# A change to a kernel

A Trainium2 kernel in Tile for eight cores. Each change is traced through the code before it is run; then its result is given, and at the end why.

## The inputs

From the reference program:

~~~python
D_MODEL = 1024
BATCH = 1
SEQ = 512
DEPTH = 2
GRID_W = 64
CTX_LEN = 256
N_MIXERS = 2
N_RWKV = (DEPTH + 1) // 2
N_GLA = DEPTH // 2
NORM_EPS = 1e-6
RWKV_HEAD = 64
RWKV_HEADS = D_MODEL // RWKV_HEAD
DECAY_LORA = 64
ICLR_LORA = 64
GATE_LORA = 128
RWKV_GN_EPS = 64e-5
GLA_HEADS = 4
GLA_QK = D_MODEL // 2
GLA_DK = GLA_QK // GLA_HEADS
GLA_DV = D_MODEL // GLA_HEADS
GLA_GATE_RANK = 16
GLA_GATE_NORM = 16.0
GLA_CHUNK = 64
GLA_CONV_CH = 2 * GLA_QK + D_MODEL
GLA_IN = GLA_CONV_CH + D_MODEL + 2 * GLA_GATE_RANK
CONV_K = 3
PEER_HEADS = 8
N_KEYS = 128
N_EXPERTS = N_KEYS * N_KEYS
PEER_QDIM = 256
PEER_TOPK = 16
PEER_BLOCK = 128
kernel_name = "hybrid_rwkv7_gla_peer_dit"
~~~

The reference program's inputs, by name, type and shape, before any split over the cores:

~~~text
x: bfloat16 [1, 512, 1024]
c: bfloat16 [1, 1024]
ctx: bfloat16 [1, 256, 1024]
c_ctx: bfloat16 [1024]
ada_w: bfloat16 [2, 1024, 6144]
ada_b: bfloat16 [2, 6144]
norm_mix: bfloat16 [2, 1024]
norm_ffn: bfloat16 [2, 1024]
rw_mix: bfloat16 [1, 6, 1024]
rw_w_rkv: bfloat16 [1, 3, 1024, 1024]
rw_w0: bfloat16 [1, 2, 1024]
rw_w1: bfloat16 [1, 2, 1024, 64]
rw_w2: bfloat16 [1, 2, 64, 1024]
rw_a0: bfloat16 [1, 2, 1024]
rw_a1: bfloat16 [1, 2, 1024, 64]
rw_a2: bfloat16 [1, 2, 64, 1024]
rw_g1: bfloat16 [1, 1024, 128]
rw_g2: bfloat16 [1, 128, 1024]
rw_k_k: bfloat16 [1, 1024]
rw_k_a: bfloat16 [1, 1024]
rw_r_k: bfloat16 [1, 16, 64]
rw_ln_w: bfloat16 [1, 1024]
rw_ln_b: bfloat16 [1, 1024]
rw_w_o: bfloat16 [1, 1024, 1024]
gla_w_in: bfloat16 [1, 1024, 3104]
gla_conv: bfloat16 [1, 3, 3, 1, 2048]
gla_gk_up: bfloat16 [1, 2, 16, 512]
gla_gk_b: bfloat16 [1, 2, 512]
gla_head_norm: bfloat16 [1, 256]
gla_w_o: bfloat16 [1, 1024, 1024]
peer_wq: bfloat16 [2, 1024, 2048]
peer_keys: bfloat16 [2, 8, 2, 128, 128]
peer_u: bfloat16 [2, 16384, 1024]
peer_v: bfloat16 [2, 16384, 1024]
final_norm: bfloat16 [1024]
~~~

## The kernel

This version passes the check below. Parts that the changes do not touch are left out, as marked.

~~~python
import concourse.bass as bass
import concourse.tile as tile
from concourse import mybir
F = mybir.dt
ACT = mybir.ActivationFunctionType
ALU = mybir.AluOpType
AX = mybir.AxisListType
GRP = [list(range(8))]
ALL8 = ("core_a", "core_b", "hbm")
KB = 1024
def input_shard_spec():
    return {
        "ada_w": (None, None, ALL8),
        "ada_b": (None, ALL8),
        "rw_w2": (None, None, None, ALL8),
        "rw_a2": (None, None, None, ALL8),
        "rw_g2": (None, None, ALL8),
        "rw_w0": (None, None, ALL8),
        "rw_a0": (None, None, ALL8),
        "rw_k_k": (None, ALL8),
        "rw_k_a": (None, ALL8),
        "rw_r_k": (None, ALL8, None),
        "rw_ln_w": (None, ALL8),
# ... lines 24 to 29 stand in the diff
        self.tc, self.nc, self.ins, self.outs = tc, tc.nc, ins, outs
        self.big, self.per, self.psp = big, per, psp
        self.n = 0
        self.cc = 0
    def b(self, name, shape, dt, off):
        self.n += 1
        return self.big.tile(shape, dt, name=f"{name}_{self.n}", offset=int(off * KB))
    def p(self, name, shape, dt):
        self.n += 1
        return self.per.tile(shape, dt, name=f"{name}_{self.n}")
    def ps(self, shape, dt=F.float32):
        self.n += 1
        return self.psp.tile(shape, dt, name=f"ps_{self.n}", tag="ps")
# ... lines 43 to 46 left out
    def gather(self, dst, src, pat):
        tc = self.tc
        with tc.collective(replica_groups=GRP, shared_outs=[dst], sems=1) as cc:
            inc = cc.remote_dma_broadcast_einops(dst, src, remote_sem=cc.sems[0], repeat=pat)
            cc.wait_inc(cc.sems[0], inc, acquire=[dst])
    def a2a(self, dst, src, pat):
        tc = self.tc
        with tc.collective(replica_groups=GRP, shared_outs=[dst], sems=1) as cc:
            inc = cc.remote_dma_broadcast_einops(dst, src, remote_sem=cc.sems[0], rearrange=pat)
            cc.wait_inc(cc.sems[0], inc, acquire=[dst])
# ... lines 57 to 60 left out
        for _ in range(iters):
# ... lines 62 to 68 left out
        ps = self.ps([128, n])
# ... lines 70 to 82 left out
        self.idh = self.p("idh", [128, 128], F.float16)
        v.tensor_copy(self.idh[:], idf[:])
        self.idb = self.p("idb", [128, 128], F.bfloat16)
# ... lines 86 to 88 left out
        self.fi = self.p("fi", [128, 128], F.int32)
        g.iota(self.fi[:], [[1, 128]], base=0, channel_multiplier=0)
        self.ih = self.p("ih", [128, 128], F.float16)
# ... lines 92 to 102 left out
    def vectors(self):
        nc, I = self.nc, self.ins
# ... lines 105 to 123 left out
        pt = self.ps([128, 128], F.bfloat16)
# ... lines 125 to 137 left out
    def ada(self, l, off):
# ... lines 139 to 142 left out
        ps = self.ps([128, 12])
# ... lines 144 to 149 left out
        mod = self.p("mod", [128, 8, 12], F.float32)
        self.gather(mod[:], mine[:].rearrange("p j s -> p (j s)"), "R p f -> S p R f")
        self.mod[l] = mod[:].rearrange("p r (j s) -> p (r j) s", s=2)
    def modAB(self, l, kind, gcol):
        nc = self.nc
        A = self.p("modA", [128, 8, 2], F.float32)
# ... lines 156 to 159 left out
    def load_x(self):
        nc, I = self.nc, self.ins
# ... lines 162 to 171 left out
    def stage_in(self):
        nc, v = self.nc, self.nc.vector
        ps = self.ps([128, 8, 128], F.bfloat16)
# ... lines 175 to 178 left out
        xT = self.xT = self.p("xT", [128, 8, 96], F.float32)
# ... lines 180 to 185 left out
    def project0(self, wts):
        nc, v = self.nc, self.nc.vector
        A, B = self.modAB(0, 0, 16)
        xn = self.xn
        hP = self.b("hP", [128, 8, 100], F.float32, 143)
        for s, (lo, hi) in enumerate(((0, 66), (66, 100))):
# ... lines 192 to 198 left out
        for (o, n, c0) in ((0, 64, 1), (64, 32, 67)):
# ... lines 200 to 210 left out
        ps = self.ps([128, 3, 96])
# ... lines 212 to 221 left out
        src = self.b("rkvs", [128, 8, 3, 96], F.float16, 122.5)
        for q, j in enumerate((0, 2, 3)):
            for half in range(2):
                ps = self.ps([128, 4, 96])
                for s in range(4):
                    S = 4 * half + s
                    for k in range(8):
                        nc.tensor.matmul(ps[:, s, :], lhsT=wts[q][:, k, S * 128:S * 128 + 128], rhs=xj[j][:, k, :], start=k == 0, stop=k == 7)
                nc.scalar.copy(src[:, 4 * half:4 * half + 4, q, :], ps[:])
        rkv = self.rkv = self.b("rkvr", [128, 8, 288], F.float16, 113)
        self.a2a(rkv[:], src[:].rearrange("p s q t -> p s (q t)"), "R p S f -> S p R f")
    def rwkv_masks(self):
        nc, v, g = self.nc, self.nc.vector, self.nc.gpsimd
        pi = self.b("pi", [128, 128], F.int32, 176)
        g.iota(pi[:], [[0, 128]], base=0, channel_multiplier=1)
        self.mk, self.lvl = [], []
        xo = self.b("xo", [128, 128], F.int32, 176.5)
# ... lines 239 to 245 stand in the diff
            self.mk.append(m)
        self.mg = []
        for d in range(2):
            m = self.p(f"mg{d}", [128, 128], F.uint16)
            v.scalar_tensor_tensor(m[:], xo[:], 64.0, self.mk[d][:, 1, :], ALU.is_lt, ALU.mult)
            self.mg.append(m)
        for d in range(2):
            neg = self.b(f"neg{d}", [128, 128], F.float32, 178 + 0.5 * d)
            v.tensor_scalar(neg[:], self.mk[1 - d][:, 0, :], -1.0, None, ALU.mult)
            lv = self.b(f"lvl{d}", [128, 7, 128], F.float16, 16 + 1.75 * d)
            for j in range(7):
                v.scalar_tensor_tensor(ge[:, 0, :], xo[:], float(1 << j), neg[:], ALU.is_ge, ALU.mult)
                v.scalar_tensor_tensor(ge[:, 1, :], xo[:], float(2 << j), neg[:], ALU.is_ge, ALU.mult)
                v.tensor_tensor(ge[:, 0, :], ge[:, 0, :], ge[:, 1, :], ALU.subtract)
                if j:
                    v.tensor_tensor(lv[:, j, :], ge[:, 0, :], self.idf[:], ALU.add)
                else:
                    v.tensor_copy(lv[:, j, :], ge[:, 0, :])
            self.lvl.append(lv)
        self.MKLB = self.b("MKLB", [128, 24, 512], F.float16, 127)
        self.Lm = self.b("Lm", [128, 24, 128], F.float16, 151)
        self.ABD = self.b("ABD", [128, 12, 128], F.float16, 157)
        self.SBD = self.b("SBD", [128, 12, 128], F.float16, 160)
    def rwkv_zero(self):
# ... lines 270 to 276 stand in the diff
        v.memset(self.bd[:], 0.0)
        v.memset(self.bd[0:64, 0:1], 1.0)
# ... lines 279 to 289 stand in the diff
                nc.tensor.transpose(ps[0:12, i, :], bt[:, 3 * q + i, :], self.idf[:])
            v.tensor_copy(self.E[:, 3 * q:3 * q + 3, :], ps[0:12, 0:3, :])
    def rwkv(self):
# ... lines 293 to 301 left out
        R, Kt, V = (self.b(nm, [128, 768], F.float16, 166 + 1.5 * q) for q, nm in enumerate("rkv"))
        for q, t in enumerate((R, Kt, V)):
# ... lines 304 to 309 left out
        ps = self.ps([128, 12])
# ... lines 311 to 315 left out
        pt = self.ps([12, 128])
# ... lines 317 to 330 left out
        half = self.p("half", [128, 4], F.float32)
# ... lines 332 to 338 left out
        for d in range(2):
# ... lines 340 to 392 left out
            for q, srcv in enumerate((qk[:, :, 0, :], ki[:], bi[:])):
                t = self.b(f"u{d}{q}", [128, 6, 128], F.float16, 175 + 1.5 * q if d == 0 else 179.5 + 1.5 * q)
                (g if q == 2 else v).tensor_tensor(t[:], srcv.bitcast(F.float32), esb, ALU.mult)
                outs3.append(t)
            tmd = []
            for q, t in enumerate(outs3):
                pt = self.ps([128, 6, 128], F.float16)
                for i in range(6):
                    nc.tensor.transpose(pt[:, i, :], t[:, i, :], self.idh[:])
                if q == 0:
                    for h in range(2):
                        n0 = h * 12 + d * 6
                        s.copy(KV[:, n0:n0 + 6, 0:64], pt[:, :, h * 64:h * 64 + 64])
                else:
                    m = self.b(f"tm{d}{q}", [128, 6, 128], F.float16, 121 + 3 * d + 1.5 * (q - 1))
                    s.copy(m[:], pt[:])
# ... lines 409 to 414 stand in the diff
                n0 = h * 12 + d * 6
                for i in range(6):
                    ps = self.ps([128, 512])
                    rhs = QK[d][hs, i, :, :].rearrange("p a b -> p (a b)")
# ... lines 419 to 424 stand in the diff
                        nc.tensor.matmul(ps[:, i, :], lhsT=QK[d][hs, 3 * q + i, 0, :], rhs=BI[d][hs, 3 * q + i, :], start=True, stop=True)
                    v.copy_predicated(Lm[:, n0 + 3 * q:n0 + 3 * q + 3, :], self.mk[1 - d][:, 0, :].unsqueeze(1).to_broadcast([128, 3, 128]), ps[:])
        T = self.b("T", [128, 24, 128], F.float16, 64)
        TT = self.b("TT", [128, 24, 128], F.float16, 70)
        X = self.b("X", [128, 24, 128], F.float16, 76)
        bc = lambda ap, n: ap.unsqueeze(1).to_broadcast([128, n, 128])
        for h in range(2):
            for d in range(2):
# ... lines 433 to 435 left out
                v.tensor_tensor(T[:, sl, :], T[:, sl, :], bc(self.idh[:], 6), ALU.add)
                v.tensor_tensor(TT[:, sl, :], MKLB[:, sl, 256:384], bc(self.lvl[1 - d][:, 0, :], 6), ALU.mult)
                v.tensor_tensor(TT[:, sl, :], TT[:, sl, :], bc(self.idh[:], 6), ALU.add)
# ... lines 439 to 498 left out
        S = self.b("S", [128, 12, 64], F.float32, 94)
        S16 = self.b("S16", [128, 12, 64], F.float16, 97)
        order = [[0, 1, 2, 3, 4, 5], [1, 0, 5, 4, 3, 2]]
        for step in range(5):
            for d in range(2):
                a_, b_ = 6 * d + order[d][step], 6 * d + order[d][step + 1]
# ... lines 505 to 515 left out
        wg = self.b("wg", [128, 6, 128], F.float32, 101.5)
# ... lines 517 to 558 left out
        st = self.b("st", [128, 4, 12], F.float32, 67)
# ... lines 560 to 572 left out
        for i in range(6):
            nc.tensor.transpose(pz[:, i, :], z16[:, i, :], self.idh[:])
        zs = self.b("zs", [128, 8, 96], F.float16, 73)
        s.copy(zs[:, :, 64:96], pz[:, 0:2, :].rearrange("p i (o t) -> p (i o) t", t=32))
        v.tensor_copy(zs[:, :, 0:64], pz[:, 2:6, :].rearrange("p i (o t) -> p (i o) t", t=64))
        zr = self.b("zr", [128, 8, 96], F.float16, 75)
        self.a2a(zr[:], zs[:], "R p S f -> S p R f")
        self.out_proj(zr, self.wo, 96, 0)
    def out_proj(self, zr, wo, n, l):
        nc, v = self.nc, self.nc.vector
        m2 = self.mod[l][:, 16:24, :]
        for q in range(2):
            ps = self.ps([128, 4, n])
# ... lines 586 to 600 stand in the diff
        self.code = self.p("code", [128, 54], F.int32)
# ... lines 602 to 638 stand in the diff
        rs = self.rstd_cols(self.xT[:, :, 0:n], n, off, off + 3)
        xn = self.b("xn2", [128, 8, n], F.float32, off)
        h = self.b("h2", [128, 8, n], F.float16, off + 4.5)
        v.tensor_tensor(xn[:], self.xT[:, :, 0:n], rs[:].unsqueeze(1).to_broadcast([128, 8, n]), ALU.mult)
        for s_, (lo, hi) in enumerate(((0, 64), (64, 96))):
            if lo >= n:
                continue
# ... lines 646 to 784 stand in the diff
        e.dma_start(wg[:, :, 256:384], re(W[:, bass.ds(pid * 128 + 1024, 128)]))
# ... lines 786 to 798 stand in the diff
        pt = self.ps([128, 32], F.bfloat16)
        nc.tensor.transpose(pt[:, 0:30], G[:, :], self.idb[0:30, 0:30])
        gv = self.gv = self.p("gv", [128, 30], F.float32)
        v.tensor_copy(gv[:], pt[:, 0:30])
        half = self.p("gvh", [128, 28], F.float32)
# ... lines 804 to 820 stand in the diff
            g.memset(t[:].rearrange("p a b -> p (a b)").bitcast(F.int32), 0)
            zl.append(t)
            if i:
                t = self.b(f"zc{i}", [128, 258], F.float16, 136 + 0.75 * i)
                g.memset(t[:].bitcast(F.int32), 0)
            zc.append(t)
        def proj(c0, m, lat):
            n, o, w = (512, 0, 64) if lat else (256, 64, 32)
            ps = self.ps([m, 8, w])
            for k in range(8):
                nc.tensor.matmul(ps[:], lhsT=wg[:, k, c0:c0 + m], rhs=hA[:, :, k, o:o + w], start=k == 0, stop=k == 7)
            return ps
        lr = self.b("lr", [32, 768], F.float16, 138.5)
        s.copy(lr[:, 256:768].rearrange("p (a b) -> p a b", a=8), proj(512, 32, True)[:])
        s.copy(lr[:, 0:256].rearrange("p (a b) -> p a b", a=8), proj(512, 32, False)[:])
# ... lines 836 to 841 left out
        src = self.b("osg", [128, 8, 2, 64], F.float16, 140)
        pg = proj(384, 128, True)
        tg = self.b("tgg", [128, 512], F.float32, 142)
# ... lines 845 to 862 stand in the diff
            for t in range(9):
                a, b_ = t // 3, t % 3
                nc.tensor.matmul(ps[:], lhsT=self.dg[:, 9 * i + t, :], rhs=zl[i][:, a:a + 8, b_:b_ + 64], start=t == 0, stop=t == 8)
            pf = ps[:].rearrange("p a b -> p (a b)")
            o = outs[i]
            s.activation(o[:, 256:768], pf, ACT.Tanh)
            v.scalar_tensor_tensor(o[:, 256:768], o[:, 256:768], 1.0, pf, ALU.add, ALU.mult)
            if i:
                ps = self.ps([128, 256])
                for t in range(3):
                    nc.tensor.matmul(ps[:], lhsT=self.dg[:, 9 * i + 3 + t, :], rhs=zc[i][:, t:t + 256], start=t == 0, stop=t == 2)
                s.activation(o[:, 0:256], ps[:], ACT.Tanh)
                v.scalar_tensor_tensor(o[:, 0:256], o[:, 0:256], 1.0, ps[:], ALU.add, ALU.mult)
        v16 = self.b("v16g", [128, 768], F.float16, 165)
        v.tensor_copy(v16[:], vv[:])
        Vt = self.b("Vtg", [128, 6, 128], F.float16, 166.5)
        pt = self.ps([128, 6, 128], F.float16)
# ... lines 880 to 882 left out
        rst = self.b("rst64", [128, 768], F.float32, 168)
# ... lines 884 to 890 left out
        for d in range(2):
# ... lines 892 to 901 left out
            s.activation(E1[:], Dl, ACT.Exp, scale=1.0 / 16)
            s.activation(Dl, Dl, ACT.Exp, scale=-1.0 / 16)
# ... lines 904 to 910 left out
                nc.tensor.matmul(ps[:, i, :], lhsT=kd[:, i * 128:i * 128 + 128], rhs=qd[:, i * 128:i * 128 + 128], start=True, stop=True)
            v.copy_predicated(AT[:, d, :, :], self.mg[d][:].unsqueeze(1).to_broadcast([128, 4, 128]), ps[:])
# ... lines 913 to 923 stand in the diff
            qdec.append(qe)
            kt = self.b(f"kt{d}", [128, 6, 128], F.float16, 132 + 1.5 * d)
            pt = self.ps([128, 6, 128], F.float16)
            for i in range(6):
                nc.tensor.transpose(pt[:, i, :], k16[:, i * 128:i * 128 + 128], self.idh[:])
            s.copy(kt[:], pt[:])
            S = Sst[d]
            for z, ch in enumerate(order[d]):
                if z >= 4:
                    if True:
# ... lines 934 to 939 stand in the diff
                nx = S[:, (z + 1) % 2, :]
                if z == 0:
                    v.tensor_copy(nx, ps[:])
                else:
                    v.scalar_tensor_tensor(nx, S[:, z % 2, :], dl[:, ch:ch + 1], ps[:], ALU.mult, ALU.add)
        po = self.ps([128, 4, 128])
        for i in range(4):
            mm = []
            for d in range(2):
                mm.append((po[:, i, :], Vt[:, 2 + i, :], AT[:, d, i, :]))
# ... lines 950 to 960 left out
        ps = self.ps([128, 4, 64])
        for hh in range(4):
# ... lines 963 to 981 left out
        ps = self.ps([128, 4, 128], F.bfloat16)
# ... lines 983 to 992 left out
def kernel(tc, ins, outs):
    nc = tc.nc
    with tc.sbuf_pool(name="per", bufs=1) as per, tc.sbuf_pool(name="big", bufs=1) as big, tc.psum_pool(name="psp", bufs=8) as psp:
        k = K(tc, ins, outs, big, per, psp)
        k.mod = {}
# ... lines 998 to 1020 left out
        nc.scalar.dma_start(lrow[:, 0:128], ins["rw_ln_w"][:, :])
        nc.scalar.dma_start(lrow[:, 128:256], ins["rw_ln_b"][:, :])
# ... lines 1023 to 1026 left out
        onesb = k.p("onesb", [1, 128], F.bfloat16)
        nc.vector.memset(onesb[:], 1.0)
        ps = k.ps([128, 256])
        nc.tensor.matmul(ps[:], lhsT=onesb[:], rhs=lrow[:], start=True, stop=True)
        k.lnr = k.p("lnr", [128, 2, 128], F.float32)
        nc.vector.tensor_copy(k.lnr[:].rearrange("p a b -> p (a b)"), ps[:])
        hid = k.hida[:].rearrange("p r (q t) -> p r q t", q=3)
# ... lines 1034 to 1052 stand in the diff
~~~

## The check

Each version is built for the chip and then run in the instruction-level simulator with its race detector on. The run must end, and the outputs must be finite and agree with the reference within bounds. A version can fail by a data race, a semaphore race, a deadlock, NaN or inf, wrong values, a read of memory that it has not written, or a refusal by the build. The simulator fills memory that was never written with NaN and refuses most reads of bytes that still belong to an earlier tile. Tile gives a tile its slot at its first write; tiles of one tag take their slots in the order in which the code first writes them, while other ready work may be reordered; a deadlock over slots is found when the kernel is built.

## Change 1, to the kernel above

~~~diff
--- before.py
+++ after.py
@@ -24,6 +24,8 @@
         "rw_ln_b": (None, ALL8),
         "peer_u": (None, ALL8, None),
         "peer_v": (None, ALL8, None),
+        "peer_wq": (None, None, ALL8),
+        "peer_keys": (None, ALL8, None, None, None),
     }
 class K:
     def __init__(self, tc, ins, outs, big, per, psp):
@@ -239,7 +241,7 @@
         v.tensor_tensor(xo[:], pi[:], self.fi[:], ALU.bitwise_xor)
         ge = self.b("ge", [128, 2, 128], F.float32, 177)
         for d in range(2):
-            m = self.b(f"mk{d}", [128, 4, 128], F.uint16, 28 + d)
+            m = self.b(f"mk{d}", [128, 4, 128], F.uint16, 19.5 + d)
             st, inc = (ALU.is_lt, ALU.is_le) if d == 0 else (ALU.is_gt, ALU.is_ge)
             for q in range(4):
                 v.tensor_tensor(m[:, q, :], pi[:], self.fi[:], (st, inc)[q % 2])
@@ -270,7 +272,7 @@
         nc, v, g = self.nc, self.nc.vector, self.nc.gpsimd
         for t in (self.MKLB, self.Lm, self.ABD, self.SBD):
             g.memset(t[:].rearrange("p a b -> p (a b)").bitcast(F.int32), 0)
-        self.rst = self.b("rst", [128, 768], F.float32, 22)
+        self.rst = self.b("rst", [128, 768], F.float32, 21.5)
         v.memset(self.rst[:], 1.0)
         v.memset(self.rst[:].rearrange("p (a b) -> p a b", a=6)[:, :, 0:1], 0.0)
         self.bd = self.p("hsel", [128, 2], F.float32)
@@ -279,11 +281,11 @@
         v.memset(self.bd[64:128, 1:2], 1.0)
         self.bdr = self.p("hselr", [128, 2], F.float32r)
         v.tensor_copy(self.bdr[:], self.bd[:])
-        bt = self.b("bdx", [128, 6, 12], F.float32, 30)
+        bt = self.p("bdx", [128, 6, 12], F.float32)
         v.memset(bt[:], 0.0)
         for i in range(6):
             v.tensor_copy(bt[:, i, 2 * i:2 * i + 2], self.bd[:])
-        self.E = self.b("E", [12, 6, 128], F.float32, 25)
+        self.E = self.b("E", [12, 6, 128], F.float32, 24.5)
         for q in range(2):
             ps = self.ps([128, 4, 128])
             for i in range(3):
@@ -409,6 +411,7 @@
                     tmd.append(m)
             QK.append(qk), KI.append(ki), BI.append(bi), Rd.append(rd), tm.append(tmd)
         MKLB, Lm = self.MKLB, self.Lm
+        ujobs = self.u_jobs(0, (163.0, 25.0))
         for h in range(2):
             hs = slice(64 * h, 64 * h + 64)
             for d in range(2):
@@ -419,6 +422,8 @@
                     nc.tensor.matmul(ps[:, 0:256], lhsT=KI[d][hs, i, :], rhs=rhs, start=True, stop=True)
                     nc.tensor.matmul(ps[:, 256:512], lhsT=BI[d][hs, i, :], rhs=rhs, start=True, stop=True)
                     v.copy_predicated(MKLB[:, n0 + i, :], self.mk[d][:].rearrange("p a b -> p (a b)"), ps[:])
+                    if ujobs and i % 3:
+                        ujobs.pop(0)()
                 for q in range(2):
                     ps = self.ps([128, 3, 128])
                     for i in range(3):
@@ -586,15 +591,15 @@
             for o in range(4):
                 for k in range(8):
                     nc.tensor.matmul(ps[:, o, :], lhsT=wo[:, k, (4 * q + o) * 128:(4 * q + o) * 128 + 128], rhs=zr[:, k, :], start=k == 0, stop=k == 7)
-            self.resid(ps, m2, q, n)
-    def resid(self, ps, m, q, n):
+            self.resid(ps, m2, q, 0, n)
+    def resid(self, ps, m, q, c0, n):
         nc, v = self.nc, self.nc.vector
-        t = self.b("rsd", [128, 4, n], F.float32, 78)
+        t = self.b("rsd", [128, 4, n], F.float32, 182.5)
         for s_, (lo, hi) in enumerate(((0, 64), (64, 96))):
-            if lo >= n:
-                continue
-            v.tensor_tensor(t[:, :, lo:hi], ps[:, :, lo:hi], m[:, 4 * q:4 * q + 4, s_:s_ + 1].to_broadcast([128, 4, hi - lo]), ALU.mult)
-        x = self.xT[:, 4 * q:4 * q + 4, 0:n]
+            lo, hi = max(lo - c0, 0), min(hi - c0, n)
+            if lo < hi:
+                v.tensor_tensor(t[:, :, lo:hi], ps[:, :, lo:hi], m[:, 4 * q:4 * q + 4, s_:s_ + 1].to_broadcast([128, 4, hi - lo]), ALU.mult)
+        x = self.xT[:, 4 * q:4 * q + 4, c0:c0 + n]
         v.tensor_tensor(x, x, t[:], ALU.add)
     def peer_consts(self):
         nc, v, g = self.nc, self.nc.vector, self.nc.gpsimd
@@ -602,37 +607,47 @@
         self.rects = ((0, 1, 16, 0), (1, 1, 8, 16), (2, 2, 5, 24), (4, 4, 3, 34), (8, 8, 1, 46))
         for a0, na, nb, off in self.rects:
             g.iota(self.code[:, off:off + na * nb].rearrange("p (a b) -> p a b", a=na), [[16, na], [1, nb]], base=16 * a0, channel_multiplier=0)
+        sel = self.sel = self.p("sel", [48, 3, 240], F.float16)
+        v.memset(sel[:], 0.0)
+        for e in range(3):
+            g.affine_select(sel[:, e, 112:128], sel[:, e, 112:128], [[-1, 16]], ALU.not_equal, 1.0, base=-16 * e, channel_multiplier=1)
         self.ia = self.p("ia", [128, 16, 16], F.float16)
         v.tensor_copy(self.ia[:], self.ih[:, 0:16].unsqueeze(2).to_broadcast([128, 16, 16]))
-    def peer_load(self, l):
+    def wq_load(self, l, off):
+        nc, v, I = self.nc, self.nc.vector, self.ins
+        w = self.b("wqh", [128, 8, 256], F.bfloat16, off)
+        nc.sync.dma_start(w[:], I["peer_wq"][l].rearrange("(k p) e -> p k e", p=128))
+        kn = self.p("keysn", [128, 2, 128], F.bfloat16)
+        nc.sync.dma_start(kn[:], I["peer_keys"][l, 0].rearrange("e n c -> n e c"))
+        kT = self.p("kT", [128, 2, 128], F.bfloat16)
+        self.wq[l], self.kT[l] = w, kT
+        def finish():
+            ps = self.ps([128, 2, 128], F.bfloat16)
+            for e in range(2):
+                nc.tensor.transpose(ps[:, e, :], kn[:, e, :], self.idb[:])
+            v.tensor_copy(kT[:], ps[:])
+        return finish
+    def u_jobs(self, l, slots):
         nc, v, s = self.nc, self.nc.vector, self.nc.scalar
-        I = self.ins
-        kn = self.b("keysn", [128, 16, 128], F.bfloat16, 176)
-        nc.sync.dma_start(kn[:], I["peer_keys"][l].rearrange("h p n c -> n (h p) c"))
-        wq = self.wq = self.b("wq", [128, 8, 2048], F.bfloat16, 0)
-        for q in range(4):
-            nc.sync.dma_start(wq[:, 2 * q:2 * q + 2, :], I["peer_wq"][l, 256 * q:256 * q + 256, :].rearrange("(k p) e -> p k e", p=128))
-        kT = self.kT = self.b("kT", [128, 16, 128], F.bfloat16, 180)
-        for q in range(2):
+        uT = self.uT = self.b("uT", [128, 8, 16, 128], F.bfloat16, 32)
+        st = {}
+        def load(i):
+            if i < 16:
+                st[i] = self.b("ust", [128, 1024], F.bfloat16, slots[i % len(slots)])
+                nc.sync.dma_start(st[i][:], self.ins["peer_u"][l, 128 * i:128 * i + 128, :])
+        def job(i, eng):
             ps = self.ps([128, 8, 128], F.bfloat16)
-            for i in range(8):
-                nc.tensor.transpose(ps[:, i, :], kn[:, 8 * q + i, :], self.idb[:])
-            s.copy(kT[:, 8 * q:8 * q + 8, :], ps[:])
-        uT = self.uT = self.b("uT", [128, 8, 16, 128], F.bfloat16, 32)
-        for q in range(4):
-            st = self.b("ust", [128, 4, 1024], F.bfloat16, 64 + 8 * q)
-            nc.sync.dma_start(st[:], I["peer_u"][l, 512 * q:512 * q + 512, :].rearrange("(i p) d -> p i d", p=128))
-            for i in range(4):
-                ps = self.ps([128, 8, 128], F.bfloat16)
-                for k in range(8):
-                    nc.tensor.transpose(ps[:, k, :], st[:, i, k * 128:k * 128 + 128], self.idb[:])
-                if i % 2:
-                    s.copy(uT[:, :, 4 * q + i, :], ps[:])
-                else:
-                    v.tensor_copy(uT[:, :, 4 * q + i, :], ps[:])
+            for k in range(8):
+                nc.tensor.transpose(ps[:, k, :], st[i][:, k * 128:k * 128 + 128], self.idb[:])
+            (s.copy if eng == 0 else v.tensor_copy)(uT[:, :, i, :], ps[:])
+            load(i + len(slots))
+        for i in range(len(slots)):
+            load(i)
+        return [lambda eng=0, i=i: job(i, eng) for i in range(16)]
+    def v_load(self, l):
         self.vw = self.b("vw", [128, 16, 1024], F.bfloat16, 64)
         for q in range(4):
-            nc.sync.dma_start(self.vw[:, 4 * q:4 * q + 4, :], I["peer_v"][l, 512 * q:512 * q + 512, :].rearrange("(i p) d -> p i d", p=128))
+            self.nc.sync.dma_start(self.vw[:, 4 * q:4 * q + 4, :], self.ins["peer_v"][l, 512 * q:512 * q + 512, :].rearrange("(i p) d -> p i d", p=128))
     def norm_h(self, l, kind, gcol, n, off):
         nc, v = self.nc, self.nc.vector
         A, B = self.modAB(l, kind, gcol)
@@ -646,139 +661,164 @@
             v.tensor_tensor(xn[:, :, lo:hi], xn[:, :, lo:hi], A[:, :, s_:s_ + 1].to_broadcast([128, 8, hi - lo]), ALU.mult)
             v.tensor_tensor(h[:, :, lo:hi], xn[:, :, lo:hi], B[:, :, s_:s_ + 1].to_broadcast([128, 8, hi - lo]), ALU.add)
         return h
-    def route(self, h, n):
+    def peer(self, l, n, during_out=()):
         nc, v, s, g = self.nc, self.nc.vector, self.nc.scalar, self.nc.gpsimd
-        qT = self.b("qT", [128, 16, n], F.float16, 168)
-        for q in range(4):
-            ps = self.ps([128, 4, n])
+        h = self.norm_h(l, 3, 32 + 8 * l, n, 96)
+        hA = self.b("hA", [128, 8, 8, n], F.float16, 144)
+        self.gather(hA[:].rearrange("p r k t -> p r (k t)"), h[:].rearrange("p k t -> p (k t)"), "R p f -> S p R f")
+        nt, nb, nh = 8 * n, 8 * n // 128, n // 2
+        per = 4 if n == 96 else 8
+        ng, w = 8 // per, per * n
+        qT = self.b("qT", [128, 2, nt], F.float16, 168)
+        for q in range(ng):
+            for e in range(2):
+                ps = self.ps([128, per, n])
+                for k in range(8):
+                    nc.tensor.matmul(ps[:], lhsT=self.wq[l][:, k, e * 128:e * 128 + 128], rhs=hA[:, per * q:per * q + per, k, :], start=k == 0, stop=k == 7)
+                (s.copy if e else v.tensor_copy)(qT[:, e, w * q:w * q + w], ps[:].rearrange("p a b -> p (a b)"))
+        act = self.b("act", [128, 16, 2, 8, nh], F.float16, 96)
+        def act_job(il, q):
+            ps = self.ps([128, per, n])
+            for k in range(8):
+                nc.tensor.matmul(ps[:], lhsT=self.uT[:, k, il, :], rhs=hA[:, per * q:per * q + per, k, :], start=k == 0, stop=k == 7)
+            s.activation(act[:, il, :, per * q:per * q + per, :].rearrange("p f r t -> p r f t"),
+                         ps[:].rearrange("p r (f t) -> p r f t", f=2), ACT.Gelu)
+        jobs = [lambda il=il, q=q: act_job(il, q) for il in range(16) for q in range(ng)]
+        def fill(m):
+            for _ in range(m):
+                if jobs:
+                    jobs.pop(0)()
+        sp = self.b("spk", [128, nb * 2, 128], F.int32, 120)
+        v16 = self.b("v16", [128, nb, 2, 16], F.float32, 127)
+        for b2 in range(nb // 2):
+            ps = self.ps([128, 4, 128])
             for i in range(4):
-                for k in range(8):
-                    c0 = (4 * q + i) * 128
-                    nc.tensor.matmul(ps[:, i, :], lhsT=self.wq[:, k, c0:c0 + 128], rhs=h[:, k, :], start=k == 0, stop=k == 7)
-            s.copy(qT[:, 4 * q:4 * q + 4, :], ps[:])
-        sp = self.b("spk", [n, 16, 128], F.int32, 120)
-        v16 = self.b("v16", [n, 16, 16], F.float32, 129)
-        for q in range(4):
-            ps = self.ps([n, 4, 128])
-            for i in range(4):
-                nc.tensor.matmul(ps[:, i, :], lhsT=qT[:, 4 * q + i, :], rhs=self.kT[:, 4 * q + i, :], start=True, stop=True)
-            v.scalar_tensor_tensor(sp[:, 4 * q:4 * q + 4, :], ps[:].bitcast(F.int32), -128, self.fi[0:n].unsqueeze(1).to_broadcast([n, 4, 128]),
+                b_, e = 2 * b2 + i // 2, i % 2
+                nc.tensor.matmul(ps[:, i, :], lhsT=qT[:, e, b_ * 128:b_ * 128 + 128], rhs=self.kT[l][:, e, :], start=True, stop=True)
+            v.scalar_tensor_tensor(sp[:, 4 * b2:4 * b2 + 4, :], ps[:].bitcast(F.int32), -128, self.fi[:].unsqueeze(1).to_broadcast([128, 4, 128]),
                                    ALU.bitwise_and, ALU.bitwise_or)
-            for i in range(4 * q, 4 * q + 4):
+            for i in range(4 * b2, 4 * b2 + 4):
                 src = sp[:, i, :].bitcast(F.float32)
-                w = self.b("mrw", [n, 128], F.float32, 128 + 0.5 * (i % 2))
-                v.max(v16[:, i, 0:8], src)
-                v.match_replace(w[:], v16[:, i, 0:8], src, -3.0e38)
-                v.max(v16[:, i, 8:16], w[:])
-        v4 = v16[:].rearrange("p (h e) a -> p h e a", e=2)
-        cand = self.b("cand", [n, 8, 54], F.float32, 130)
-        for a0, na, nb, off in self.rects:
-            v.tensor_tensor(cand[:, :, off:off + na * nb].rearrange("p h (a b) -> p h a b", a=na),
-                            v4[:, :, 0, a0:a0 + na].unsqueeze(3).to_broadcast([n, 8, na, nb]),
-                            v4[:, :, 1, 0:nb].unsqueeze(2).to_broadcast([n, 8, na, nb]), ALU.add)
+                wk = self.b("mrw", [128, 128], F.float32, 128 + 0.5 * (i % 2))
+                dst = v16[:, i // 2, i % 2, :]
+                v.max(dst[:, 0:8], src)
+                v.match_replace(wk[:], dst[:, 0:8], src, -3.0e38)
+                v.max(dst[:, 8:16], wk[:])
+        fill(ng * 5)
+        cand = self.b("cand", [128, nb, 54], F.float32, 130)
+        for a0, na, nbb, off in self.rects:
+            v.tensor_tensor(cand[:, :, off:off + na * nbb].rearrange("p h (a b) -> p h a b", a=na),
+                            v16[:, :, 0, a0:a0 + na].unsqueeze(3).to_broadcast([128, nb, na, nbb]),
+                            v16[:, :, 1, 0:nbb].unsqueeze(2).to_broadcast([128, nb, na, nbb]), ALU.add)
         ci = cand[:].bitcast(F.int32)
-        v.scalar_tensor_tensor(ci, ci, -256, self.code[0:n].unsqueeze(1).to_broadcast([n, 8, 54]), ALU.bitwise_and, ALU.bitwise_or)
-        ii = self.b("ii", [n, 256], F.int32, 134)
-        v.tensor_scalar(ii[:], v16[:].rearrange("p a b -> p (a b)").bitcast(F.int32), 127, None, ALU.bitwise_and)
-        ih = self.b("ih2", [n, 8, 2, 16], F.float16, 135)
+        v.scalar_tensor_tensor(ci, ci, -256, self.code[:].unsqueeze(1).to_broadcast([128, nb, 54]), ALU.bitwise_and, ALU.bitwise_or)
+        ii = self.b("ii", [128, nb * 32], F.int32, 134)
+        v.tensor_scalar(ii[:], v16[:].rearrange("p h e a -> p (h e a)").bitcast(F.int32), 127, None, ALU.bitwise_and)
+        ih = self.b("ih2", [128, nb, 2, 16], F.float16, 135)
         v.tensor_copy(ih[:].rearrange("p h e a -> p (h e a)"), ii[:])
         rep = []
         for e in range(2):
-            t = self.b(f"rep{e}", [n, 8, 16, 16], F.float16, 136 + 4 * e)
-            s.copy(t[:], ih[:, :, e, :].unsqueeze(3).to_broadcast([n, 8, 16, 16]))
+            t = self.b(f"rep{e}", [128, nb, 16, 16], F.float16, 136 + 3 * e)
+            s.copy(t[:], ih[:, :, e, :].unsqueeze(3).to_broadcast([128, nb, 16, 16]))
             rep.append(t)
-        c16 = self.b("c16", [n, 8, 16], F.float32, 132)
-        for hh in range(8):
-            w = self.b("mrc", [n, 54], F.float32, 128 + 0.5 * (hh % 2))
+        c16 = self.b("c16", [128, nb, 16], F.float32, 132)
+        for hh in range(nb):
+            wk = self.b("mrc", [128, 54], F.float32, 128 + 0.5 * (hh % 2))
             v.max(c16[:, hh, 0:8], cand[:, hh, :])
-            v.match_replace(w[:], c16[:, hh, 0:8], cand[:, hh, :], -3.0e38)
-            v.max(c16[:, hh, 8:16], w[:])
-        ex = self.b("ex", [n, 8, 16], F.float32, 132.5)
-        v.tensor_tensor(ex[:], c16[:], c16[:, :, 0:1].to_broadcast([n, 8, 16]), ALU.subtract)
-        s.activation(ex[:], ex[:], ACT.Exp)
-        sm = self.b("sm", [n, 2, 8], F.float32, 133)
-        g3 = self.b("g3", [n, 3, 128], F.float16, 133.25)
-        cd = self.b("cd", [n, 2, 128], F.int32, 134)
-        cf = self.b("cf", [n, 2, 128], F.float16, 135)
+            v.match_replace(wk[:], c16[:, hh, 0:8], cand[:, hh, :], -3.0e38)
+            v.max(c16[:, hh, 8:16], wk[:])
+        ex = self.b("ex", [128, 2, nb, 16], F.float32, 132.5)
+        v.tensor_tensor(ex[:, 0], c16[:], c16[:, :, 0:1].to_broadcast([128, nb, 16]), ALU.subtract)
+        s.activation(ex[:, 1], ex[:, 0], ACT.Tanh, scale=0.5)
+        fill(ng * 2)
+        sm = self.b("sm", [128, 2, nb], F.float32, 133.5)
+        g3 = self.b("g3", [128, nb, 3, 16], F.float16, 133.625)
+        cd = self.b("cd", [128, 2, nb * 16], F.int32, 134.25)
+        cf = self.b("cf", [128, 2, nb * 16], F.float16, 135.5)
         cc = c16[:].rearrange("p a b -> p (a b)").bitcast(F.int32)
         v.tensor_scalar(cd[:, 0, :], cc, 255, 4, ALU.bitwise_and, ALU.logical_shift_right)
         v.tensor_scalar(cd[:, 1, :], cc, 15, None, ALU.bitwise_and)
         v.tensor_copy(cf[:], cd[:])
         for e in range(2):
-            eq = self.b(f"eq{e}", [n, 8, 16, 16], F.float16, 120 + 4 * e)
-            v.tensor_tensor(eq[:], cf[:, e, :].rearrange("p (h j) -> p h j", h=8).unsqueeze(2).to_broadcast([n, 8, 16, 16]),
-                            self.ia[0:n].unsqueeze(1).to_broadcast([n, 8, 16, 16]), ALU.is_equal)
+            eq = self.b(f"eq{e}", [128, nb, 16, 16], F.float16, 120 + 3 * e)
+            v.tensor_tensor(eq[:], cf[:, e, :].rearrange("p (h j) -> p h j", h=nb).unsqueeze(2).to_broadcast([128, nb, 16, 16]),
+                            self.ia[:].unsqueeze(1).to_broadcast([128, nb, 16, 16]), ALU.is_equal)
             v.tensor_tensor(eq[:], eq[:], rep[e][:], ALU.mult)
-            for w in (8, 4, 2):
-                v.tensor_tensor(eq[:, :, 0:w, :], eq[:, :, 0:w, :], eq[:, :, w:2 * w, :], ALU.add)
-            v.tensor_tensor(g3[:, e, :].rearrange("p (h j) -> p h j", h=8), eq[:, :, 0, :], eq[:, :, 1, :], ALU.add)
-        v.tensor_reduce(sm[:, 0, :], ex[:], AX.X, ALU.add)
+            for wd in (8, 4, 2):
+                v.tensor_tensor(eq[:, :, 0:wd, :], eq[:, :, 0:wd, :], eq[:, :, wd:2 * wd, :], ALU.add)
+            v.tensor_tensor(g3[:, :, e, :], eq[:, :, 0, :], eq[:, :, 1, :], ALU.add)
+        v.tensor_scalar(ex[:, 0], ex[:, 1], -1.0, 1.0, ALU.mult, ALU.add)
+        v.reciprocal(ex[:, 0], ex[:, 0])
+        v.scalar_tensor_tensor(ex[:, 0], ex[:, 1], 1.0, ex[:, 0], ALU.add, ALU.mult)
+        v.tensor_reduce(sm[:, 0, :], ex[:, 0], AX.X, ALU.add)
         v.reciprocal(sm[:, 1, :], sm[:, 0, :])
-        v.tensor_tensor(g3[:, 2, :].rearrange("p (h j) -> p h j", h=8), ex[:], sm[:, 1, :].unsqueeze(2).to_broadcast([n, 8, 16]), ALU.mult)
-        pt = self.ps([128, 3, 128], F.float16)
+        v.tensor_tensor(g3[:, :, 2, :], ex[:, 0], sm[:, 1, :].unsqueeze(2).to_broadcast([128, nb, 16]), ALU.mult)
+        fill(ng * 2)
+        pt = self.ps([48, nb, 128], F.float16)
+        for b_ in range(nb):
+            nc.tensor.transpose(pt[:, b_, :], g3[:, b_].rearrange("p e j -> p (e j)"), self.idh[:])
+        rs_ = self.b("rts", [128, nt], F.float16, 175)
+        rr = self.b("rtr", [128, 8, n], F.float16, 177)
+        v.tensor_copy(rs_[0:48, :], pt[:].rearrange("p a b -> p (a b)"))
+        self.a2a(rr[:], rs_[:].rearrange("p (o t) -> p o t", o=8), "R p S f -> S p R f")
+        fill(ng)
+        pg = self.ps([128, 3, n])
         for e in range(3):
-            nc.tensor.transpose(pt[:, e, 0:n], g3[:, e, :], self.idh[0:n, 0:n])
+            for hh in range(8):
+                nc.tensor.matmul(pg[:, e, :], lhsT=self.sel[:, e, 112 - 16 * hh:240 - 16 * hh], rhs=rr[0:48, hh, :], start=hh == 0, stop=hh == 7)
         gT = self.b("gT", [128, 3, n], F.float32, 173)
-        v.tensor_copy(gT[:], pt[:, :, 0:n])
-        return gT
-    def peer(self, l, n):
-        nc, v, s, g = self.nc, self.nc.vector, self.nc.scalar, self.nc.gpsimd
-        h = self.norm_h(l, 3, 32 + 8 * l, n, 96)
-        hA = self.b("hA", [128, 8, 8, n], F.float16, 144)
-        self.gather(hA[:].rearrange("p r k t -> p r (k t)"), h[:].rearrange("p k t -> p (k t)"), "R p f -> S p R f")
-        gT = self.route(h, n)
-        Gs = self.b("Gs", [128, 8, 16, n], F.float16, 0)
-        for c in range(n // 8):
-            A = self.b("ohA", [128, 8, 128], F.float16, 156 + 4 * (c % 3))
-            B = self.b("ohB", [128, 8, 128], F.float16, 158 + 4 * (c % 3))
-            for t in range(8):
-                tt = 8 * c + t
-                v.tensor_scalar(A[:, t, :], self.ih[:], gT[:, 0, tt:tt + 1], None, ALU.is_equal)
-                v.tensor_scalar(B[:, t, :], self.ih[:], gT[:, 1, tt:tt + 1], gT[:, 2, tt:tt + 1], ALU.is_equal, ALU.mult)
+        v.tensor_copy(gT[:], pg[:])
+        Gr = []
+        for hf in range(2):
+            Gs = self.b(f"Gs{hf}", [128, 8, 16, nh], F.float16, 12 * hf)
+            for c in range(nh // 8):
+                A = self.b("ohA", [128, 8, 128], F.float16, 156 + 4 * (c % 3))
+                B = self.b("ohB", [128, 8, 128], F.float16, 158 + 4 * (c % 3))
+                for t in range(8):
+                    tt = nh * hf + 8 * c + t
+                    v.tensor_scalar(A[:, t, :], self.ih[:], gT[:, 0, tt:tt + 1], None, ALU.is_equal)
+                    v.tensor_scalar(B[:, t, :], self.ih[:], gT[:, 1, tt:tt + 1], gT[:, 2, tt:tt + 1], ALU.is_equal, ALU.mult)
+                fill(1)
+                for q in range(2):
+                    ps = self.ps([128, 4, 128])
+                    for t in range(4):
+                        nc.tensor.matmul(ps[:, t, :], lhsT=B[:, 4 * q + t, :], rhs=A[:, 4 * q + t, :], start=True, stop=True)
+                    t0 = 8 * c + 4 * q
+                    s.copy(Gs[:, :, :, t0:t0 + 4], ps[:].rearrange("p t (o l) -> p o l t", o=8))
+            gr = self.b(f"Gr{hf}", [128, 8, 16, nh], F.float16, 120 + 12 * hf)
+            self.a2a(gr[:].rearrange("p r l t -> p r (l t)"), Gs[:].rearrange("p o l t -> p o (l t)"), "R p S f -> S p R f")
+            Gr.append(gr)
+        fill(99)
+        extra = list(during_out)
+        wd = 8 * nh
+        orc = []
+        for hf in range(2):
+            for il in range(16):
+                v.tensor_tensor(act[:, il, hf], act[:, il, hf], Gr[hf][:, :, il, :], ALU.mult)
+            os_ = self.b(f"os{hf}", [128, 8, 8, nh], F.float16, 6 * hf)
+            for dt in range(8):
+                ps = self.ps([128, 8, nh])
+                for il in range(16):
+                    nc.tensor.matmul(ps[:].rearrange("p a b -> p (a b)"), lhsT=self.vw[:, il, dt * 128:dt * 128 + 128], rhs=act[:, il, hf].rearrange("p a b -> p (a b)"), start=il == 0, stop=il == 15)
+                (s.copy if dt % 2 else v.tensor_copy)(os_[:, :, dt, :], ps[:])
+                if hf == 0 and extra:
+                    extra.pop(0)()
+            oc = self.b(f"orc{hf}", [128, 8, 8, nh], F.float16, 12 + 6 * hf)
+            self.a2a(oc[:].rearrange("p r k t -> p r (k t)"), os_[:].rearrange("p o k t -> p o (k t)"), "R p S f -> S p R f")
+            orc.append(oc)
+        for hf in range(2):
             for q in range(2):
-                ps = self.ps([128, 4, 128])
-                for t in range(4):
-                    nc.tensor.matmul(ps[:, t, :], lhsT=B[:, 4 * q + t, :], rhs=A[:, 4 * q + t, :], start=True, stop=True)
-                t0 = 8 * c + 4 * q
-                s.copy(Gs[:, :, :, t0:t0 + 4], ps[:].rearrange("p t (o l) -> p o l t", o=8))
-        Gr = self.b("Gr", [128, 8, 16, n], F.float16, 120)
-        self.a2a(Gr[:].rearrange("p r l t -> p r (l t)"), Gs[:].rearrange("p o l t -> p o (l t)"), "R p S f -> S p R f")
-        act = self.b("act", [128, 16, 8 * n], F.float16, 96)
-        w = 4 * n if n == 96 else 8 * n
-        per = 4 if n == 96 else 8
-        for il in range(16):
-            for q in range(8 // per):
-                ps = self.ps([128, per, n])
-                for k in range(8):
-                    nc.tensor.matmul(ps[:], lhsT=self.uT[:, k, il, :], rhs=hA[:, per * q:per * q + per, k, :], start=k == 0, stop=k == 7)
-                s.activation(act[:, il, w * q:w * q + w], ps[:].rearrange("p a b -> p (a b)"), ACT.Gelu)
-        for il in range(16):
-            a3 = act[:, il, :].rearrange("p (r t) -> p r t", r=8)
-            v.tensor_tensor(a3, a3, Gr[:, :, il, :], ALU.mult)
-        os_ = self.b("os", [128, 8, 8, n], F.float16, 120)
-        for dt in range(8):
-            for q in range(8 // per):
-                ps = self.ps([128, per, n])
-                for il in range(16):
-                    nc.tensor.matmul(ps[:].rearrange("p a b -> p (a b)"), lhsT=self.vw[:, il, dt * 128:dt * 128 + 128], rhs=act[:, il, w * q:w * q + w], start=il == 0, stop=il == 15)
-                if (dt + q) % 2:
-                    s.copy(os_[:, per * q:per * q + per, dt, :], ps[:])
-                else:
-                    v.tensor_copy(os_[:, per * q:per * q + per, dt, :], ps[:])
-        orc = self.b("orc", [128, 8, 8, n], F.float16, 132)
-        self.a2a(orc[:].rearrange("p r k t -> p r (k t)"), os_[:].rearrange("p o k t -> p o (k t)"), "R p S f -> S p R f")
-        for q in range(2):
-            ps = self.ps([128, 4, n])
-            for r in range(8):
-                nc.tensor.matmul(ps[:], lhsT=self.idh[:], rhs=orc[:, r, 4 * q:4 * q + 4, :], start=r == 0, stop=r == 7)
-            self.resid(ps, self.mod[l][:, 40:48, :], q, n)
+                ps = self.ps([128, 4, nh])
+                for r in range(8):
+                    nc.tensor.matmul(ps[:], lhsT=self.idh[:], rhs=orc[hf][:, r, 4 * q:4 * q + 4, :], start=r == 0, stop=r == 7)
+                self.resid(ps, self.mod[l][:, 40:48, :], q, nh * hf, nh)
     def gla_load(self):
         nc, v, I = self.nc, self.nc.vector, self.ins
         e = nc.gpsimd
         pid = e.partition_id()
         hd = (pid // 2) * 128
         W = I["gla_w_in"][0]
-        wg = self.wg = self.b("wgla", [128, 8, 544], F.bfloat16, 96)
+        wg = self.wg = self.b("wgla", [128, 8, 544], F.bfloat16, 144)
         re = lambda ap: ap.rearrange("(k p) e -> p k e", p=128)
         e.dma_start(wg[:, :, 0:128], re(W[:, bass.ds(hd, 128)]))
         e.dma_start(wg[:, :, 128:256], re(W[:, bass.ds(hd + 512, 128)]))
@@ -786,13 +826,13 @@
         e.dma_start(wg[:, :, 384:512], re(W[:, bass.ds(pid * 128 + 2048, 128)]))
         e.dma_start(wg[:, :, 512:544], re(W[:, 3072:3104]))
         C = I["gla_conv"][0].rearrange("a b o c -> (a b o) c")
-        G = self.b("grows", [30, 128], F.bfloat16, 105)
+        G = self.b("grows", [30, 128], F.bfloat16, 152.5)
         e.dma_start(G[0:9, :], C[:, bass.ds(hd, 128)])
         e.dma_start(G[9:18, :], C[:, bass.ds(hd + 512, 128)])
         e.dma_start(G[18:27, :], C[:, bass.ds(pid * 128 + 1024, 128)])
         e.dma_start(G[27:29, :], I["gla_gk_b"][0][:, bass.ds(hd, 128)])
         e.dma_start(G[29:30, :], I["gla_head_norm"][:, bass.ds((pid % 2) * 128, 128)])
-        gk = self.gk = self.b("gku", [32, 2, 128], F.bfloat16, 105.5)
+        gk = self.gk = self.b("gku", [32, 2, 128], F.bfloat16, 153)
         v.memset(gk[:], 0.0)
         for d in range(2):
             e.dma_start(gk[16 * d:16 * d + 16, d, :], I["gla_gk_up"][0, d][:, bass.ds(hd, 128)])
@@ -804,17 +844,22 @@
         v.tensor_scalar(half[:, 0:27], gv[:, 0:27], 0.5, None, ALU.mult)
         v.tensor_scalar(half[:, 27:28], gv[:, 29:30], 0.5, None, ALU.mult)
         self.hn2 = half[:, 27:28]
-        dg = self.dg = self.b("diag", [128, 27, 128], F.float16, 106)
-        for i in range(27):
-            v.tensor_scalar(dg[:, i, :], self.idh[:], half[:, i:i + 1], None, ALU.mult)
+        self.dg = self.b("diag", [128, 27, 128], F.float16, 156)
+        self.ghalf = half
+    def gla_diag(self, lo, hi):
+        for i in range(lo, hi):
+            self.nc.vector.tensor_scalar(self.dg[:, i, :], self.idh[:], self.ghalf[:, i:i + 1], None, ALU.mult)
+    def gla_wo(self):
         self.wo1 = self.b("wo1", [128, 8, 1024], F.bfloat16, 0)
-        nc.sync.dma_start(self.wo1[:], I["gla_w_o"][0].rearrange("(k p) e -> p k e", p=128))
-    def gla(self):
+        self.nc.sync.dma_start(self.wo1[:], self.ins["gla_w_o"][0].rearrange("(k p) e -> p k e", p=128))
+    def gla(self, uj):
         nc, v, s, g = self.nc, self.nc.vector, self.nc.scalar, self.nc.gpsimd
         h = self.norm_h(1, 0, 24, 96, 113)
         hA = self.b("hAg", [128, 8, 8, 96], F.float16, 120)
         self.gather(hA[:].rearrange("p r k t -> p r (k t)"), h[:].rearrange("p k t -> p (k t)"), "R p f -> S p R f")
         wg = self.wg
+        for _ in range(4):
+            uj.pop(0)(1)
         zl, zc = [], []
         for i in range(3):
             t = self.b(f"zl{i}", [128, 10, 66], F.float16, 132 + 1.5 * i)
@@ -845,18 +890,20 @@
         s.activation(tg[:], pg[:].rearrange("p a b -> p (a b)"), ACT.Tanh, scale=0.5)
         v.scalar_tensor_tensor(tg[:], tg[:], 1.0, pg[:].rearrange("p a b -> p (a b)"), ALU.add, ALU.mult)
         v.tensor_scalar(src[:, :, 1, :], tg[:].rearrange("p (a b) -> p a b", a=8), self.hn2, None, ALU.mult)
-        pre = self.b("pre", [128, 2, 768], F.float32, 144)
+        pre = self.b("pre", [128, 2, 768], F.float32, 96)
         for d in range(2):
             for n0, n in ((0, 256), (256, 512)):
                 ps = self.ps([128, n])
                 nc.tensor.matmul(ps[:], lhsT=self.gk[:, d, :], rhs=lr[:, n0:n0 + n], start=True, stop=True)
                 s.activation(pre[:, d, n0:n0 + n], ps[:], ACT.Identity, bias=self.gv[:, 27 + d:28 + d])
-        la = self.b("la", [128, 2, 768], F.float32, 150)
+        la = self.b("la", [128, 2, 768], F.float32, 102)
         s.activation(la[:], pre[:], ACT.Abs)
         s.activation(la[:], la[:], ACT.Exp, scale=-1.0)
         s.activation(la[:], la[:], ACT.Ln, bias=1.0)
         v.scalar_tensor_tensor(la[:], pre[:], 0.0, la[:], ALU.min, ALU.subtract)
-        q, k, vv = (self.b(nm, [128, 768], F.float32, 156 + 3 * i) for i, nm in enumerate("qkv"))
+        for _ in range(4):
+            uj.pop(0)()
+        q, k, vv = (self.b(nm, [128, 768], F.float32, 108 + 3 * i) for i, nm in enumerate("qkv"))
         outs = [q, k, vv]
         for i in (1, 2, 0):
             ps = self.ps([128, 8, 64])
@@ -913,11 +960,11 @@
             ke = self.b(f"ke{d}", [128, 12, 64], F.float32, 146)
             v.tensor_tensor(ke[:], last.to_broadcast([128, 12, 64]), c3, ALU.subtract)
             s.activation(ke[:], ke[:], ACT.Exp, scale=1.0 / 16)
-            k16 = self.b(f"k16{d}", [128, 768], F.float16, 113 + 1.5 * d)
+            k16 = self.b(f"k16{d}", [128, 768], F.float16, 96 + 1.5 * d)
             v.tensor_tensor(k16[:], k[:], ke[:].rearrange("p a b -> p (a b)"), ALU.mult)
             dl = self.p("dl", [128, 12], F.float32)
             s.activation(dl[:].unsqueeze(2), last, ACT.Exp, scale=1.0 / 16)
-            eq = self.b(f"eqd{d}", [128, 512], F.float32, 116 + 2 * d)
+            eq = self.b(f"eqd{d}", [128, 512], F.float32, (99, 117)[d])
             s.activation(eq[:], c[:, 256:768], ACT.Exp, scale=1.0 / 16)
             qe = self.b(f"qe{d}", [128, 512], F.float16, 140 + 40 + d)
             v.scalar_tensor_tensor(qe[:], q[:, 256:768], sc, eq[:], ALU.mult, ALU.mult)
@@ -934,6 +981,8 @@
                         s.copy(S16[:, d, ch - 4, :], S[:, z % 2, :])
                 if z == 11:
                     break
+                if z % 2 and uj:
+                    uj.pop(0)()
                 r0 = 64 * (ch % 2)
                 ps = self.ps([128, 128])
                 nc.tensor.matmul(ps[:], lhsT=kt[r0:r0 + 64, ch // 2, :], rhs=Vt[r0:r0 + 64, ch // 2, :], start=True, stop=True)
@@ -1034,19 +1083,27 @@
         k.hg = k.p("hg", [128, 6, 128], F.float16)
         nc.gpsimd.tensor_copy(k.hg[:, 0:2, :].rearrange("p i (o t) -> p (i o) t", t=32), hid[:, :, 2, 64:96])
         nc.gpsimd.tensor_copy(k.hg[:, 2:6, :].rearrange("p i (o t) -> p (i o) t", t=64), hid[:, :, 2, 0:64])
+        k.wq, k.kT = {}, {}
+        kfin = [k.wq_load(0, 28)]
         k.wo = k.b("wo", [128, 8, 1024], F.bfloat16, 0)
         nc.sync.dma_start(k.wo[:], ins["rw_w_o"][0].rearrange("(k p) e -> p k e", p=128))
         k.rwkv()
         k.dump("dbg_x1", k.xT[:], [128, 8, 96], F.float32)
         k.peer_consts()
-        k.peer_load(0)
+        kfin.append(k.wq_load(1, 24))
+        k.v_load(0)
+        for f in kfin:
+            f()
         k.ada(1, 96)
-        k.peer(0, 96)
+        k.peer(0, 96, [k.gla_load] + [lambda i=i: k.gla_diag(9 * i, 9 * i + 9) for i in range(3)])
         k.dump("dbg_x2", k.xT[:], [128, 8, 96], F.float32)
-        k.gla_load()
-        k.gla()
+        k.gla_wo()
+        uj = k.u_jobs(1, (16, 18, 20, 22))
+        k.v_load(1)
+        k.gla(uj)
+        for j in uj:
+            j()
         k.dump("dbg_x3", k.xT[:], [128, 8, 96], F.float32)
-        k.peer_load(1)
         k.peer(1, 64)
         k.dump("dbg_x4", k.xT[:], [128, 8, 96], F.float32)
         k.final()
~~~

### Trace

1. Hunks in order.
 - Spec: `peer_wq` and `peer_keys` become one head per core.
 - Masks move to 19.5 and 20.5, `rst` to 21.5, `E` to 24.5, and `bdx` to the per pool.
 - `rwkv` gains `u_jobs(0, (163.0, 25.0))`, with `ust` stages of 2 KiB and `uT` at 32..64.
 - `resid` gets a column start `c0` and moves to 182.5.
 - `sel` [48, 3, 240] is new. `wq_load`, `u_jobs` and `v_load` replace `peer_load`.
 - `peer` routes one head for all 8n tokens, with a new a2a from `rts` (175) to `rtr` (177), and G and output in halves.
 - GLA moves its weights to 144..162.75 and its work tiles to 96..119. The main body is reordered.

2. Low map, in KiB. `wo` is 0..16. `lvl` is 16..19.5, as 7*128*2 bytes is 1.75. Masks are 19.5..21.5, `rst` 21.5..24.5, `E` 24.5..27.5, `wqh` 28..32. These do not overlap. Stage 25..27 lies inside `E`. Whether `E` is read after the `u_jobs` call is in lines left out, as are any rwkv tiles in 32..64, so nothing rests on them.

3. Do the rwkv jobs run out, or leave a remainder? `if ujobs and i % 3` fires for i = 1, 2, 4, 5, so four per (h, d) and sixteen in all. Job 0 transposes from `st[0]`, copies to `uT[:, :, 0, :]`, then `load(2)` reuses slot 163. Job 15 calls `load(17)`, which does nothing. The PSUM tile is 8*128*2 = 2048 bytes, one bank, written and drained inside the job, so no slot is held across another request.

4. Shard shapes: 2048/8 = 256 columns match `w` [128, 8, 256], and `I["peer_keys"][l, 0]` is (2, 128, 128), matching "e n c -> n e c". Both layers' `keysn` are loaded before either `finish` runs. `p` gives each a numbered name, and `mod` for both layers already lives that way, with `mod[0]` read after `ada(1)`. The two do not contend. `wqh` for layer 1 sits at 24..28; later tiles `Gs1` and `orc1` end at 24 and the GLA stages at 16..24, so it survives to `peer(1, 64)`.

5. `resid` by hand. For n=96 halves: c0=0, n=48 gives s0 0..48, and s1 has lo 64 > hi 48, skipped. c0=48 gives s0 0..16 and s1 16..48. For n=64, c0=32: s0 0..32, s1 lo=32, hi=32, skipped. All of `t` is written before the add each time.

6. Query and scores. For n=96: per=4, ng=2, `qT` has 768 columns, filled 0..384 and 384..768. Blocks nb=6; b2 = 0, 1, 2 fills `sp` rows 0..3, 4..7, 8..11. For n=64: per=8, ng=1, nb=4. PSUM tiles are 1536 and 2048 bytes. `v16[:, i // 2, i % 2]` follows the same head-half order as the matmul's `b_, e`.

7. Small tiles for nb=6: `cand` 130..131.27, `c16` 132..132.375, `ex` 132.5..133.25, `sm` 133.5, `g3` 133.625..134.1875, `ii` 134..134.75, `cd` 134.25..135, `ih2` 135..135.375, `cf` 135.5..135.875. `g3` and `cd` overlap `ii`, whose only reader, the copy into `ih`, comes earlier in the code. The new softmax is (1+tanh(x/2))/(1-tanh(x/2)) = exp(x). With x ≤ 0 the divisor lies in 1..2, so no infinity comes from it.

8. The transport of the routed triples. The transpose writes `pt` [48, nb, 128], and `v.tensor_copy(rs_[0:48, :], ...)` writes partitions 0..47 of `rs_`. But `rs_ = self.b("rts", [128, nt], F.float16, 175)` has 128 partitions, and `self.a2a(rr[:], rs_[:].rearrange("p (o t) -> p o t", o=8), ...)` takes all of them as source. Does any line write partitions 48..127? `rs_` is made in `peer`, named only in these three places, and no memset touches it. `a2a` hands `src` unsliced to `remote_dma_broadcast_einops`.

9. What do those bytes hold? For n=96 the range is 175..176.5. In rwkv, `u{d}{q}` for d=0, q=0 is [128, 6, 128] f16 at 175, the same 1536 bytes on all 128 partitions. So on partitions 48..127 the last printed owner is that earlier tile, and were it some other tile or none, the bytes would still not be written under `rts`. The consumer matmul reads only `rr[0:48, hh, :]`, so no bad value would reach the result. The send's read itself is still of unwritten bytes, and the check refuses that whether or not the result uses them. Slot waits do not help, because they order the owners but write nothing.

10. Selector. `affine_select` on window 112..127 keeps 0 where p-16e-j ≠ 0 and puts 1 at p = 16e+j. For hh=0 the slice is 112..240, so output row j; for hh=7 it is 0..128, so row 112+j. K is 48 on both operands. Groups e = 0, 1, 2 share a bank, but each finishes before the next `start`. The Trainium skill's page on PSUM says a first matmul clears flag bits in the bank and not data, so finished groups keep their sums.

11. Remaining `peer`. `Gs` halves are 12 KiB at 0 and 12, with t0 up to 44 within 48. `Gr` is 120..144, over dead routing tiles. `fill(99)` empties the 32 jobs before `act` is multiplied. `gla_load` runs after that, so `hA` at 144..156 has all its readers issued before `wgla` takes 144..152.5; `diag` at 156..162.75 covers old one-hot tiles. The four extras are popped at dt 0..3 of the first half.

12. GLA. Four jobs before `zl`, four after `la`, and at z = 1, 3, 5, 7, 9 the remaining eight. Stages 16..24 are clear of `wo1` 0..16. `pre` 96..102 is last read into `la`, before `k16` and `eq0` at 99 take those bytes. `eq1` 117..119 covers the dead `h2`. Nothing found among the printed lines.

13. Weighing. The one certain fault is step 8: on every schedule of the first `peer` call, each core sends 80 partitions of `rts` that nothing wrote. Unseen space and `E` lifetime are only possible faults. A pass would need the collective's source read to go unchecked. The forecast is a refused read at the `rts` exchange.

Verdict before the run: it reads memory that it has not written, or goes out of bounds (chance of passing: 22 in 100).

### Result

The version read memory that it had not written, or went out of bounds.

~~~text
concourse.bass_interp.WorkerFailure: Worker process crashed during simulation: 1 (exit code 1)
Worker 1 raised RuntimeError: Attempt to read data for sbuf tensor rts_507_3122 (id: 228) accessed memory that's potentially conflicting with
- u00_129_861 (line 38, id: 110)
~~~

## Trying a fix

Steps 8 and 9 found this fault: `rts_507_3122` is the `rts` tile at 175 KiB, and `u00_129_861` is the earlier tile that still owns partitions 48..127 there. The repair here writes those partitions before the `a2a` reads them; a whole-tile zero leaves the exchange's shape alone.

~~~diff
--- before.py
+++ after.py
@@ -759,4 +759,5 @@
             nc.tensor.transpose(pt[:, b_, :], g3[:, b_].rearrange("p e j -> p (e j)"), self.idh[:])
         rs_ = self.b("rts", [128, nt], F.float16, 175)
+        v.memset(rs_[:], 0.0)
         rr = self.b("rtr", [128, 8, n], F.float16, 177)
         v.tensor_copy(rs_[0:48, :], pt[:].rearrange("p a b -> p (a b)"))
~~~

The memset becomes the first write of `rts`, so it takes 175..176.5 from `u00` on all 128 partitions, and the copy into 0..47 follows it. The exchange then reads only written bytes, for n=96 and n=64 alike, and no space is added. The other exchanges in `peer` send fully written tiles. What remains is a fault hidden later, most likely in the moved GLA tiles or where left-out tiles share their bytes. Chance of passing: 76 in 100.

The patched version passed the check.

The run confirms that, with every partition of `rts` written, the refusal is gone and the results agree; the patched version was not run on a chip. The patch cures the fault that the check reports: it writes the bytes that are sent, and it switches no check off. It gives up nothing of the change, at the price of one memset on the Vector queue per `peer` call, and the 80 zeroed partitions still travel. Sending only `rs_[0:48]` into `rr[0:48]` would also leave the unwritten rows out of the read; the printed lines do not show whether the collective takes 48 partitions.

## Why change 1 failed

The deciding rule is the check's: most reads of bytes that still belong to an earlier tile are refused, and this send's read of its source is one of them. An exchange with `rearrange=` is a push, so each core reads its own source, and what the receiver later uses does not narrow that read.

Before the change there was no such send. Each core routed its own tokens, and `gT` was copied straight from the transposed `g3`.

By the code a chip would get right values even from the failing version: the selector matmul reads only `rr[0:48, hh, :]`, so the stale rows travel and are never used. The objection is the checker's (chip not run).

The trace in hindsight. The forecast was right. Steps 8 and 9 decided it and hold. One detail in step 11 is false: "`fill(99)` empties the 32 jobs". At n=96 the earlier calls pop 10, 4, 4 and 2 jobs and the twelve `fill(1)` calls pop the last 12, so `fill(99)` finds none. Its conclusion stands, since every job still comes before the multiply. The patched version passes, which clears the doubts over `E` against the stage at 25 (steps 2 and 13) and over unseen GLA lines (step 12), as far as the simulator goes. Those steps rested partly on left-out lines.

To carry over. When a tile is filled only on some partitions and then handed whole to a collective or any other reader, compare the partitions written with those read, even if only the written ones are used later.
